# A change to a kernel

A Trainium2 kernel in Tile. Each change is traced through the code before it is run; then its result is given, and at the end why.

## The inputs

From the reference program:

~~~python
D_MODEL = 1024
BATCH = 1
SEQ = 512
DEPTH = 2
GRID_W = 64
CTX_LEN = 256
EPS = 1e-6
N_MIXERS = 4
D_MIX = D_MODEL
D_GROUP = D_MIX // N_MIXERS
A_HEADS = 4
A_DH = D_GROUP // A_HEADS
B_HEADS = 4
B_DH = D_GROUP // B_HEADS
WIN_H = 8
WIN_W = 16
C_HEADS = 4
C_DV = D_GROUP // C_HEADS
C_DK = C_DV // 2
C_GATE_RANK = 16
C_GATE_NORM = 16.0
D_HEADS = 4
D_NOPE = D_GROUP // D_HEADS
D_V = D_GROUP // D_HEADS
D_ROPE = D_NOPE // 2
ROPE_FREQS = D_ROPE // 4
ROPE_BASE = 10000.0
D_Q_RANK = 3 * D_GROUP // 4
D_KV_RANK = D_GROUP // 2
MLA_SCALE = (D_NOPE + D_ROPE) ** -0.5
Q_BLOCK = 128
CHUNK = 64
N_GROUPS = 4
EXPERTS_PER_GROUP = 8
N_EXPERTS = N_GROUPS * EXPERTS_PER_GROUP
TOP_K = 2
D_EXPERT = D_MODEL // 4
MOE_BLOCK = 256
IN_SIZES = (
    D_GROUP, D_GROUP, D_GROUP, D_GROUP, D_GROUP,
    D_GROUP, D_GROUP, D_GROUP,
    C_HEADS * C_DK, C_HEADS * C_DK, C_HEADS * C_DV, C_HEADS * C_DV,
    C_GATE_RANK, C_GATE_RANK,
    D_Q_RANK, D_KV_RANK, D_ROPE,
)
~~~

The reference program's inputs, by name, type and shape:

~~~text
x: float32 [1, 512, 1024]
c: float32 [1, 1024]
ctx: float32 [1, 256, 1024]
c_ctx: float32 [1024]
w_mod: float32 [2, 1024, 6144]
b_mod: float32 [2, 6144]
norm1_g: float32 [2, 1024]
norm2_g: float32 [2, 1024]
w_in: float32 [2, 1024, 3200]
w_out: float32 [2, 1024, 1024]
hgrn_lb_logits: float32 [2, 2, 256]
hgrn_norm_g: float32 [2, 256]
na_rpb: float32 [2, 4, 15, 31]
gla_wg_f: float32 [2, 16, 128]
gla_bg_f: float32 [2, 128]
gla_wg_b: float32 [2, 16, 128]
gla_bg_b: float32 [2, 128]
gla_norm_g: float32 [2, 256]
mla_q_norm_g: float32 [2, 192]
mla_w_uq: float32 [2, 192, 384]
mla_kv_norm_g: float32 [2, 128]
mla_w_ukv: float32 [2, 128, 512]
moe_w_rg: float32 [2, 1024, 4]
moe_b_rg: float32 [2, 4]
moe_w_re: float32 [2, 1024, 32]
moe_b_re: float32 [2, 32]
moe_w_gu: float32 [2, 32, 1024, 512]
moe_w_dn: float32 [2, 32, 256, 1024]
final_norm_g: float32 [1024]
~~~

## The kernel

This version passes the check below. Parts that the changes do not touch are left out, as marked.

~~~python
import math
from contextlib import ExitStack
import numpy as np
import concourse.bass as bass
import concourse.tile as tile
from concourse import mybir
from concourse._compat import with_exitstack
F32 = mybir.dt.float32
F32R = mybir.dt.float32r
BF16 = mybir.dt.bfloat16
I32 = mybir.dt.int32
AF = mybir.ActivationFunctionType
ALU = mybir.AluOpType
AX = mybir.AxisListType
P = 128
D = 1024
KT = 8
NT = 6
T = 768
# ... lines 20 to 27 left out
XGS = 2
EARLY = 3
YE = 3
# ... lines 31 to 33 left out
TOKS = ((256, 512), (0, 256))
def constants():
# ... lines 36 to 44 left out
    cst["masks"] = np.concatenate([ident, m_up, m_lo, half, ustrict], axis=1)
    inv = f(10000.0) ** (-np.arange(8, dtype=f) / f(8))
    t = np.arange(512)
    ang = np.stack([(t // 64).astype(f)[:, None] * inv, (t % 64).astype(f)[:, None] * inv], axis=1)
    co, si = np.cos(ang).astype(f), np.sin(ang).astype(f)
    C = np.zeros((32, 512), f)
    S = np.zeros((32, 512), f)
# ... lines 52 to 54 left out
        S[d] = si[:, a, q] * (f(-1) if part == 0 else f(1))
    cst["rope"] = np.stack([C, S], axis=0)
# ... lines 57 to 72 left out
    cst["lev"] = np.stack([u.astype(f) for u in lv] + [u.T.astype(f) for u in lv], axis=1).reshape(P, -1)
    return cst
@with_exitstack
def hybrid_kernel(ctx: ExitStack, tc: tile.TileContext, a: dict, out: bass.AP, dbg=None, stop=None):
    nc = tc.nc
    V, S, G, TE = nc.vector, nc.scalar, nc.gpsimd, nc.tensor
    def dump(name, ap, dst=None):
        if dbg is not None and name in dbg:
            nc.sync.dma_start(dbg[name] if dst is None else dst(dbg[name]), ap)
    def bc(ap, axis, n):
        dims = [list(x) for x in ap.ap]
        dims.insert(axis + 1, [0, n])
        return bass.AP(tensor=ap.tensor, offset=ap.offset, ap=dims)
    stacks = []
    sides = ["left", "right"]
    class Pools(ExitStack):
        def pool(self, name, side="left", bufs=1):
            side = sides[side == "right"]
            return self.enter_context(tc.tile_pool(name=name, bufs=bufs, side=side, reuse_waits="tile"))
        def close(self):
            if self in stacks:
                stacks.remove(self)
            if rings and rings[-1][0] is self:
# ... lines 96 to 108 left out
    cp = base.enter_context(tc.tile_pool(name="cp", bufs=1, side="left", reuse_waits="tile"))
    dr = base.enter_context(tc.tile_pool(name="dr", bufs=1, space=bass.MemoryType.DRAM))
    PHASES = dict(P=dict(pj=(2, 1), mm=(4, 1), pt=(2, 1)),
                  N=dict(sc=(2, 2), pj=(2, 1), at=(2, 1)),
# ... lines 113 to 116 left out
    def phase(name):
# ... lines 118 to 120 left out
        cur["pool"] = {t: cur["pools"].enter_context(
            tc.tile_pool(name=f"ps{name}{t}", bufs=1, space=bass.MemoryType.PSUM, reuse_waits="tile"))
# ... lines 123 to 129 left out
    def pmm():
        return psum("mm")
    def ppj():
        t = psum("pj")
        return t[:, 0, :] if len(t.shape) == 3 else t
# ... lines 135 to 143 left out
    def open_ring(n):
        p_ = pools()
        rings.append((p_, p_.pool("ring", side="right"), n))
        return p_
    def ring(shape, dtype=F32):
        _, p_, n_ = rings[-1]
        return p_.tile(shape, dtype, name="w", tag="w", bufs=n_)
    LNEXP = "natural_log_exp_and_others"
    def ln_exp():
        tc.keep_in_program_order(S.preload_act_table_set(LNEXP))
    phase("P")
    masks = cp.tile([P, 5, P], F32, name="masks")
    nc.sync.dma_start(masks, a["k_masks"].rearrange("p (m i) -> p m i", m=5))
    ident, m_up, m_lo, halves, ustr = (masks[:, n, :] for n in range(5))
    ones = cp.tile([P, P], F32, name="ones")
    V.memset(ones, 1.0)
    ones_bf = cp.tile([P, P], BF16, name="ones_bf")
    V.memset(ones_bf, 1.0)
    ustr_bf = cp.tile([P, P], BF16, name="ustr_bf")
    V.tensor_copy(ustr_bf, ustr)
    rst = cp.tile([P, T], F32, name="rst")
    V.memset(rst, 1.0)
    V.memset(rst.rearrange("p (n t) -> p n t", t=P)[:, :, 0:1], 0.0)
    eps = cp.tile([P, 1], F32, name="eps")
    V.memset(eps, EPS)
    mhalf = cp.tile([P, 1], F32, name="mhalf")
    V.memset(mhalf, -0.5)
    iota = cp.tile([P, P], F32, name="iota")
    iota_i = cp.tile([P, P], I32, name="iota_i")
    G.iota(iota_i, pattern=[[1, P]], base=0, channel_multiplier=0)
# ... lines 174 to 179 stand in the diff
    G.iota(tok1_i[:, 1], pattern=[[P, NT]], base=0, channel_multiplier=0)
    V.tensor_copy(tok1, tok1_i)
    none1 = cp.tile([P, 1], F32, name="none1")
    V.tensor_scalar(none1, tok1[:, 0, 0:1], float(T), None, op0=ALU.add)
    TBL = dr.tile([NEXP // 2, P, 40], I32, name="TBL")
    MOD = [dr.tile([2, 6 * D], F32, name=f"MOD{L}") for L in range(DEPTH)]
    XA = dr.tile([T + P, D], F32, name="XA")
    XG = dr.tile([T, D], F32, name="XG")
    NVD = dr.tile([512, 256], F32, name="NVD")
    RW = 4 * 15 * 64
    RW2 = RW + 64 * 8 + 16
    GD = dr.tile([4, P, T], F32, name="GD")
    OD = dr.tile([4, P, T], F32, name="OD")
    SHR = dr.tile([P, RW2], F32, name="SHR")
    def x_src(L, n):
        if L == 0:
            return a["ctx"][0, n * P:(n + 1) * P, :] if n < 2 else a["x"][0, (n - 2) * P:(n - 1) * P, :]
        return XA[n * P:(n + 1) * P, :]
    crow = cp.tile([16, P], F32, name="crow")
    nc.scalar.dma_start(crow[0:8], a["c"][0].rearrange("(k p) -> k p", p=P))
    nc.scalar.dma_start(crow[8:16], a["c_ctx"].rearrange("(k p) -> k p", p=P))
    S.activation(crow, crow, AF.Silu)
    cT = cp.tile([P, KT, 32], F32, name="cT")
# ... lines 203 to 206 left out
    lbt = cp.tile([P, 2, 4], F32, name="lbt")
    with nc.allow_non_contiguous_dma(reason="small"):
        nc.scalar.dma_start(lbt, a["hgrn_lb_logits"].rearrange("l d (q p) -> p l (d q)", p=P))
    lbm = cp.tile([P, 4], F32, name="lbm")
    V.tensor_tensor(lbm, lbt[:, 0], lbt[:, 1], op=ALU.max)
    V.tensor_tensor(lbt, lbt, bc(lbm, 0, 2), op=ALU.subtract)
# ... lines 213 to 215 left out
    V.tensor_tensor(lbt, lbt, bc(lbm, 0, 2), op=ALU.mult)
    lb1 = cp.tile([P, 4], F32, name="lb1")
    V.tensor_tensor(lb1, lbt[:, 0], lbt[:, 1], op=ALU.add)
    V.tensor_tensor(lb1, lb1, lbt[:, 0], op=ALU.subtract)
    llb = cp.tile([P, 2, 4], F32, name="llb")
    lz = cp.tile([P, 2, 4], F32, name="lz")
    V.tensor_copy(llb[:, 0], lb1)
    V.tensor_scalar(llb[:, 1], lb1, -1.0, 1.0, op0=ALU.mult, op1=ALU.add)
    V.tensor_scalar(lz, llb, 1e-18, -1e30, op0=ALU.is_lt, op1=ALU.mult)
    V.tensor_scalar_max(llb, llb, 1e-18)
    S.activation(llb, llb, AF.Ln)
    V.tensor_tensor(llb, llb, lz, op=ALU.add)
    llb_d = cp.tile([P, 4], F32, name="llb_d")
    V.tensor_tensor(llb_d, llb[:, 1], llb[:, 0], op=ALU.subtract)
    def mm(o, lhsT, rhs, start, stop, **kw):
        TE.matmul(o, lhsT, rhs, start=start, stop=stop, **kw)
    def rstd_of(dst, ss, n):
        S.activation(dst, ss, AF.Ln, bias=eps[0:dst.shape[0]], scale=1.0 / n)
        S.activation(dst, dst, AF.Exp, scale=-0.5)
    def rstd_col(ss, n):
        G.tensor_scalar(ss, ss, 1.0 / n, EPS, op0=ALU.mult, op1=ALU.add)
        G.tensor_tensor(ss, ss, mhalf, op=ALU.pow)
    def col_load(dst, vec, n, eng=None):
        with nc.allow_non_contiguous_dma(reason="small"):
            (eng or nc.sync).dma_start(dst, vec.rearrange("(k p) -> p k", k=n))
    def row_bcast(dst, vec):
        n = vec.shape[-1]
        src = bass.AP(tensor=vec.tensor, offset=vec.offset, ap=[[0, P], [1, n]])
        nc.sync.dma_start(dst, src)
    ABs = [cp.tile([P, 2, 2, KT], F32, name=f"AB{L}") for L in range(DEPTH)]
    AB2s = [cp.tile([P, 2, 2, KT], F32, name=f"ABb{L}") for L in range(DEPTH)]
    bmt = [cp.tile([P, P], F32, name=f"bmt{i}") for i in range(2)]
    for t_ in bmt:
        V.memset(t_, 0.0)
    def modulation(L, gs):
        for g in gs:
            cs = slice(g * 512, (g + 1) * 512)
# ... lines 253 to 256 left out
            for k in range(KT):
# ... lines 258 to 260 left out
                for j in range(4):
                    mm(pm[32 * j:32 * j + 32, 0:P], cT[:, k, :], wt[:, k % 4, j * P:(j + 1) * P], k == 0, k == KT - 1)
            mr = cp.tile([P, P], F32, name="mr", tag="mr", bufs=2)
# ... lines 264 to 268 left out
            if g == 3:
                g1 = cp.tile([P, KT], F32, name="g1", tag="g1", bufs=1)
                col_load(g1, a["norm1_g"][L], KT)
                for w in range(2):
                    V.scalar_tensor_tensor(ABs[L][:, w, 1], ABs[L][:, w, 1], 1.0, g1, op0=ALU.add, op1=ALU.mult)
            if g in (8, 9):
                g2 = cp.tile([P, P], F32, name="g2", tag="g2", bufs=1)
# ... lines 276 to 289 left out
    def mod_bcast(wk, L, v, w, tag, bufs=1):
        t = wk.tile([P, D], F32, name=tag, tag=tag, bufs=bufs)
# ... lines 292 to 294 left out
    def staged(items, *stages):
        items = [*items]
        stages = [f_ for f_ in stages if f_]
# ... lines 298 to 301 left out
    def layer(L):
        last = L == DEPTH - 1
        qt0 = 2 if last else 0
        N = NT - qt0
        q_ = slice(qt0, NT)
# ... lines 307 to 316 left out
        class Env:
# ... lines 318 to 320 left out
            def i(self, shape=(P, T), dtype=F32):
                return self.wi.tile(list(shape), dtype, name="i", tag="i", bufs=self.ni)
            def s(self, shape=(P, T), dtype=F32):
                return self.ws.tile(list(shape), dtype, name="s", tag="s", bufs=self.ns)
            def small(self, shape, nm, bufs=2, dtype=F32):
                return (self.ws or self.wi).tile(list(shape), dtype, name=nm, tag=nm, bufs=bufs)
        class Units(Env):
            nm = "u"
            def i(self, shape=(P, T), dtype=F32):
                return self.wi.tile(list(shape), dtype, name=self.nm, tag="u", bufs=self.ni)
            s = i
        def drain(*gens):
            for g_ in gens:
                for _ in g_:
                    pass
        def weave(*gens):
            st_ = [[g_, 0, n_] for g_, n_ in gens]
# ... lines 338 to 344 left out
        def take(g_, n_):
            for _ in range(n_):
                try:
                    next(g_)
# ... lines 349 to 351 left out
        def chain(*gens):
            for g_ in gens:
                yield from g_
        def norm1(E, halloc, then=None):
            n1 = pools()
            wk = n1.pool("n1p")
            hts = wk.tile([P, 4, 2 * P], F32, name="htmp")
            nh = [0]
            AB = ABs[L]
            E.h = [halloc(k) for k in range(KT)]
            xn = {}
            def fetch(n):
                xn[n] = wk.tile([P, D], F32, name=f"xn{n}")
                nc.sync.dma_start(xn[n], x_src(L, n))
            def square(n):
# ... lines 367 to 370 left out
                junk = wk.tile([P, D], F32, name="junk", tag="junk", bufs=1)
# ... lines 372 to 376 left out
            def scale(n):
                x_, ss = sss.pop(n)
                V.tensor_scalar(xn[n], x_, ss, None, op0=ALU.mult)
            def turn(n1_):
# ... lines 381 to 384 left out
                ts_ = slice(n0 * P, (n0 + 2) * P)
                for k in range(KT):
                    pt = pmm()
# ... lines 388 to 390 left out
                    if len(E.h[k]) == 1:
                        S.activation(E.h[k][0][:, ts_], pt[:, 0:2 * P], AF.Identity, bias=bi, scale=sc)
                    else:
                        tmp = hts[:, nh[0] % 4]
                        nh[0] += 1
                        S.activation(tmp, pt[:, 0:2 * P], AF.Identity, bias=bi, scale=sc)
# ... lines 397 to 400 left out
            staged(range(NT), fetch, square, scale, turn)
            n1.close()
        def split_to(hi, lo, src):
            V.tensor_copy(hi, src)
            V.tensor_tensor(lo, src, hi.bitcast(F32), op=ALU.subtract)
        def wchunk(pieces, split=True):
            raw = ring([P, KT, 256])
            o = 0
            for c0, cn in pieces:
                nc.sync.dma_start(raw[:, :, o:o + cn], w_in[:, c0:c0 + cn].rearrange("(k p) c -> p k c", p=P))
                o += cn
            if not split:
                return (raw,)
            hi = ring([P, KT, 256], F32R)
            S.activation(hi[:, :, 0:o], raw[:, :, 0:o], AF.Copy)
            lo = ring([P, KT, 256], F32R)
            V.tensor_tensor(lo[:, :, 0:o], raw[:, :, 0:o], hi[:, :, 0:o].bitcast(F32), op=ALU.subtract)
# ... lines 418 to 420 left out
        def fm(E, wt, c0, M, evac, groups=(0, 1)):
            for w in groups:
                t0, cnt = TOKS[w]
                pm = ppj()
                todo = [(k, x, y) for k in range(KT) for x, y in passes(wt, E.h)]
                for i, (k, x, y) in enumerate(todo):
                    mm(pm[0:M, 0:cnt], wt[x][:, k, c0:c0 + M], E.h[k][y][:, t0:t0 + cnt], i == 0, i == len(todo) - 1)
                evac(pm[0:M, 0:cnt], t0, cnt, w)
                yield
        def tm(E, wt, c0, n_, evac, tiles):
            for n in tiles:
                pm = ppj()
                todo = [(k, x, y) for k in range(KT) for x, y in passes(wt, E.h)]
                for i, (k, x, y) in enumerate(todo):
                    mm(pm[:, 0:n_], E.h[k][y][:, n * P:(n + 1) * P], wt[x][:, k, c0:c0 + n_], i == 0, i == len(todo) - 1)
                evac(pm[:, 0:n_], n)
# ... lines 437 to 442 left out
        def at_of(ap, blk, pos):
            n = ap.shape[-1] // blk
            return v3(ap, blk)[:, :, pos:pos + 1].to_broadcast([ap.shape[0], n, blk])
        def log_sig(dst, z, tmp):
            S.activation(tmp, z, AF.Abs)
            S.activation(tmp, tmp, AF.Exp, scale=-1.0)
            S.activation(tmp, tmp, AF.Ln, bias=1.0)
            V.scalar_tensor_tensor(dst, z, 0.0, tmp, op0=ALU.min, op1=ALU.subtract)
        def safe_att(E, hpp, dk, q, k, d, cc, qsc, gsc, att):
            for li, s in enumerate((64, 32, 16, 8, 4, 2, 1, 0)):
                eq, ek = E.s(), E.s()
                if s:
# ... lines 455 to 458 left out
                    V.tensor_tensor(v3(dd, 2 * s), v3(cc, 2 * s), at_of(cc, 2 * s, s - 1 if d == 0 else s), op=ALU.subtract)
                    sg = 1.0 if d == 0 else -1.0
                    for o_, g_, c_, w_ in ((eq, sg, qsc, q), (ek, -sg, 1.0, k)):
                        V.tensor_scalar(o_, dd, g_, 0.0, op0=ALU.mult, op1=ALU.min)
                        S.activation(o_, o_, AF.Exp, scale=gsc)
                        V.scalar_tensor_tensor(o_, o_, c_, w_, op0=ALU.mult, op1=ALU.mult)
# ... lines 465 to 468 left out
                for h in range(hpp):
                    sl = slice(h * dk, h * dk + dk)
                    for n in qtiles:
                        pa = pmm()
                        ts_ = slice(n * P, (n + 1) * P)
# ... lines 474 to 477 left out
        def recurrence(E, npt, hpp, dk, q_of, kg_of, v_of, qsc, gsc, blk, levels, gate_of, gcol, orow, safe, flag, prepared=None):
# ... lines 479 to 481 left out
            def prepare(q2, d):
# ... lines 483 to 485 left out
                V.tensor_tensor_scan(c, rst, g, 0.0, op0=ALU.mult, op1=ALU.add)
                cc = c
                if d == 1:
                    cc = g
                    V.tensor_tensor(cc, c, g, op=ALU.subtract)
# ... lines 491 to 493 left out
                if shared:
                    mid = v3(cc, P)[:, :, P // 2 - 1 if d == 0 else P // 2]
                    un = E.small([P, NT], "un")
                    V.tensor_tensor(un, end, mid, op=ALU.subtract)
# ... lines 498 to 503 left out
                    for sl in ((slice(0, 5),) if d == 0 else (slice(0, 2), slice(3, 6))):
                        S.activation(dec[:, sl], dec[:, sl], AF.Exp, scale=gsc)
                else:
                    e0, e1 = E.s(), E.s()
                    dd = e1 if d == 0 else e0
                    V.tensor_tensor(v3(dd, P), at_of(c, P, P - 1), v3(cc, P), op=ALU.subtract)
                    S.activation(e0, c if d == 0 else dd, AF.Exp, scale=gsc)
                    S.activation(e1, dd if d == 0 else cc, AF.Exp, scale=gsc)
                    S.activation(dec, end, AF.Exp, scale=gsc)
                    V.scalar_tensor_tensor(e0, e0, qsc, q, op0=ALU.mult, op1=ALU.mult)
                    (V if safe else G).tensor_tensor(e1, e1, k, op=ALU.mult)
# ... lines 515 to 522 left out
                else:
# ... lines 524 to 526 left out
                    if shared:
                        e1, e0 = kb
                q0s[q2, d] = e0
                sts[q2, d] = (e1, dec)
            def states(q2, d):
                e1, dec = sts[q2, d]
# ... lines 533 to 763 left out
        def na_project(E, nq, nk, nv):
# ... lines 765 to 784 left out
            for q2 in range(2):
                yield from fm(E, wt, q2 * P, P,
                              lambda p, t0, cnt, w, q2=q2: V.tensor_copy(perm(nk[q2][:, t0:t0 + cnt], w), nat(p, w)))
# ... lines 788 to 804 left out
        def weighted(E, sums, vs, PT, dst, src=lambda p_: p_):
            V.reciprocal(sums, sums)
            r64 = E.small([P, 2, 64], "r64", 2)
            V.tensor_copy(r64, sums.unsqueeze(2).to_broadcast([P, 2, 64]))
            po = ppo()
            for hh in range(2):
                mm(po[64 * hh:64 * hh + 64, P:2 * P], r64[:, hh], ident, True, True, skip_group_check=True)
            rs = E.small([P, P], "rs", 2)
            S.copy(rs, po[:, P:2 * P])
            for i, v_ in enumerate(vs):
                for hh in range(2):
                    mm(po[64 * hh:64 * hh + 64, 0:P], v_[:, 64 * hh:64 * hh + 64], PT[hh][:, i, :], i == 0,
                       i == len(vs) - 1, skip_group_check=True)
            V.tensor_tensor(dst, src(po[:, 0:P]), src(rs), op=ALU.mult)
        def na(E, nq, nk, nv):
# ... lines 820 to 865 left out
            def values(hp, tq):
                mx, sbs, nkey, keys = todo.pop((hp, tq))
                PT = []
# ... lines 869 to 940 left out
        def mla_qkv(E, hu, cs, c2, w_, r):
            c0, c1 = cs
            rope, wq, wk_ = w_
            swp = [p ^ 8 for p in range(32)]
# ... lines 945 to 969 left out
            for t_ in (2, 0, 1):
                if t_ == 2:
                    qr = E.s()
                for w in (0, 1):
                    t0, cnt = TOKS[w]
# ... lines 975 to 998 left out
        def mla(E, r):
            qs, ks, mv = r
            fulls, todo = {}, {}
            def scores(hp, n):
# ... lines 1003 to 1005 left out
                for hh in range(2):
                    for u0 in range(0, nkey, 512):
                        u1_ = min(u0 + 512, nkey)
# ... lines 1009 to 1020 left out
            def values(hp, n):
                mx, sbs, nkey = todo.pop((hp, n))
                PT = []
# ... lines 1024 to 1046 left out
        def hu(shape=(P, T)):
            return hp_.tile(list(shape), F32, name="h", tag="h", bufs=2 * KT)
# ... lines 1049 to 1054 left out
        def early(n0):
            for wt, c0, dst in ((ws_[0], 0, c2), (ws_[1], 0, gq), (ws_[1], P, gk)):
                if dst is not gq or n0 >= qt0:
                    ts_ = slice(n0 * P, (n0 + 2) * P)
                    pm = ppj()
                    todo = [(k, x, y) for k in range(KT) for x, y in passes(wt, E.h)]
# ... lines 1061 to 1085 left out
        fi = rp_.tile([1, 1], I32, name="fi", tag="fi", bufs=1)
        def strongest():
            fm_ = rp_.tile([P, 1], F32, name="fmax", tag="fmax", bufs=1)
            V.tensor_reduce(fm_, flags, axis=AX.X, op=ALU.max)
# ... lines 1090 to 1092 left out
            V.tensor_reduce(fx, pt[0:1, 0:P], axis=AX.X, op=ALU.max)
# ... lines 1094 to 1100 left out
        if L == 0:
            zero = E.small([P, 256], "zero", 1)
            fixed(G.memset(zero, 0.0))
            fixed(nc.gpsimd.dma_start(XA[T:T + P, :].rearrange("p (a b) -> p a b", b=256), bc(zero, 0, 4)))
        phase("N")
# ... lines 1106 to 1131 left out
        slots = list(enumerate(SLOTS[L]))
        wpools = [poolA, None, None]
        NW = sum(SLOTS[L])
        def wslot():
            i = pieces[0] % NW
            pieces[0] += 1
            for p_, n_ in slots:
                if i < n_:
                    return wpools[p_].tile([P, 2048], F32, name=f"w{p_}", tag=f"w{p_}", bufs=n_ + XGS * (p_ == 2))
                i -= n_
# ... lines 1142 to 1176 left out
        def split_chunk(raw):
# ... lines 1178 to 1180 left out
            V.tensor_tensor(lo, raw, hi.bitcast(F32), op=ALU.subtract)
# ... lines 1182 to 1184 left out
        def pacc():
            acc[0] += 1
            return pmm() if acc[0] % 5 < 3 else psc()
# ... lines 1188 to 1193 left out
        with tc.If(strong > RANGE_MAX):
# ... lines 1195 to 1220 left out
        tabp = wpools[1] = eb.pool("moew1")
        pr, ph = pools(), pools()
        wr_ = pr.pool("rout")
        wk = ph.pool("outp")
# ... lines 1225 to 1227 left out
        def x_chunk(c):
            cs = slice(c * 256, (c + 1) * 256)
            xc = wk.tile([P, N, 256], F32, name="xc", tag="xc", bufs=4 if last else 2)
            for lo, n_, src in ((0, CTXN, a["ctx"][0]), (CTXN, T - CTXN, a["x"][0] if L == 0 else XA[CTXN:T, :])):
                if lo or not last:
                    n0 = lo // P - qt0
                    nc.sync.dma_start(xc[:, n0:n0 + n_ // P], src[:, cs].rearrange("(n p) d -> p n d", p=P))
            gr = wk.tile([P, 2, len(ws), 256], F32, name="gr", tag="gr", bufs=2)
# ... lines 1236 to 1241 left out
        wr = wk.tile([P, KT, 36], F32, name="wr")
# ... lines 1243 to 1245 left out
        br = wk.tile([P, 36], F32, name="br")
# ... lines 1247 to 1249 left out
        for w in ws:
            wa[w] = wk.tile([P, KT, 36], F32, name=f"wa{w}")
            V.tensor_tensor(wa[w], wr, AB2s[L][:, w, 1, :].unsqueeze(2).to_broadcast([P, KT, 36]), op=ALU.mult)
            pm = ppt()
            for k in range(KT):
                mm(pm[0:1, 0:36], AB2s[L][:, w, 0, k:k + 1], wr[:, k, :], k == 0, k == KT - 1)
            wrow = wk.tile([1, 36], F32, name="wrow", tag="wrow", bufs=2)
            V.tensor_copy(wrow, pm[0:1, 0:36])
            mm(pm[:, 64:100], ones[0:1, :], wrow, True, True, skip_group_check=True)
            wb[w] = wk.tile([P, 36], F32, name=f"wb{w}")
            V.tensor_tensor(wb[w], pm[:, 64:100], br, op=ALU.add)
        lgp = ppo()
        lg = wr_.tile([P, N, 36], F32, name="lg")
        ssq = wk.tile([P, NT, 4], F32, name="ssq")
        ss = wk.tile([P, NT], F32, name="ss")
        nlg = [0]
        def evacuate(c, j, pm, us):
            w = 0 if j else 1
            cs = slice(c * 256, (c + 1) * 256)
            m = us.stop - us.start
            t0 = 2 * j + us.start
            ts_ = slice(t0 * P, (t0 + m) * P)
            xc, gr = xcs[c]
            tmp = wk.tile([P, 2, 256], F32, name="tmpo", tag="tmpo", bufs=2)[:, us]
            xs = xc[:, t0 - qt0:t0 - qt0 + m]
            V.tensor_tensor(tmp, pm.rearrange("p (u c) -> p u c", u=2)[:, us], bc(gr[:, 0, w], 0, m), op=ALU.mult)
# ... lines 1276 to 1280 left out
            xT = wk.tile([P, 2, 2, P], F32, name="xT", tag="xT", bufs=2)
            (S.copy if c < 3 else V.tensor_copy)(xT[:, 0:m], pt[:, 0:m * 2 * P].rearrange("p (u k t) -> p u k t", u=m, k=2))
            nc.sync.dma_start(XA[ts_, cs].rearrange("(u p) d -> p u d", u=m), xs)
            xg = xs
            if not last:
                xg = wk.tile([P, 2, 256], F32, name="xg", tag="xg", bufs=2)[:, us]
                G.tensor_tensor(xg, xs, bc(gr[:, 1, w], 0, m), op=ALU.mult)
            nc.sync.dma_start(XG[ts_, cs].rearrange("(u p) d -> p u d", u=m), xg)
            for u in range(m):
                S.activation(tmp[:, u], xs[:, u], AF.Square, accum_out=ssq[:, t0 + u, c:c + 1])
                for kk in range(2):
                    o = (t0 + u - qt0) * 36
                    mm(lgp[:, o:o + 36], xT[:, u, kk], wa[w][:, 2 * c + kk, :], nlg[0] == 0, nlg[0] == N * KT - 1,
                       skip_group_check=True)
# ... lines 1295 to 1297 left out
            js_ = slice(t0, t0 + m)
            jq = slice(t0 - qt0, t0 + m - qt0)
            V.tensor_reduce(ss[:, js_], ssq[:, js_], axis=AX.X, op=ALU.add)
            G.tensor_scalar(ss[:, js_], ss[:, js_], 1.0 / D, EPS, op0=ALU.mult, op1=ALU.add)
            G.tensor_tensor(ss[:, js_], ss[:, js_], mhalf.to_broadcast([P, m]), op=ALU.pow)
            V.tensor_tensor(lg[:, jq], lgp[:, 0:N * 36].rearrange("p (n e) -> p n e", n=N)[:, jq],
                            ss[:, js_].unsqueeze(2).to_broadcast([P, m, 36]), op=ALU.mult)
            V.tensor_tensor(lg[:, jq], lg[:, jq], bc(wb[w], 0, m), op=ALU.add)
# ... lines 1306 to 1309 left out
        for c in range(4):
# ... lines 1311 to 1313 left out
            for kh in range(2):
                if (c, kh) != (0, 0):
                    wt = split_chunk(raw)
                    raw = raw_chunk(2 * c + kh + 1)
                    n_ = min(wpre, 1)
                    prefetch(n_)
                    wpre -= n_
                for j in js:
                    for u in range(2):
                        n = 2 * j + u
                        for k in range(4):
                            for x_, y_ in ((0, 0), (0, 1), (1, 0)):
                                mm(pms[j][:, u * 256:(u + 1) * 256], osplit[KO[4 * kh + k]][y_][:, n * P:(n + 1) * P], wt[x_][:, k, :],
                                   (kh, u, k, x_, y_) == (0, 0, 0, 0, 0), (kh, u, k, x_) == (1, 1, 3, 1), skip_group_check=True)
                        if kh and c == 3:
                            evacuate(c, j, pms[j], slice(u, u + 1))
                    if kh and c < 3:
                        evacuate(c, j, pms[j], slice(0, 2))
# ... lines 1332 to 1338 left out
        xg2 = [wpools[2].tile([P, 2, D], F32, name="w2", tag="w2", bufs=SLOTS[L][2] + XGS) for _ in range(2)]
        xgs, xgx = [xg2[0][:, 0], xg2[0][:, 1], xg2[1][:, 0]], [xg2[1][:, 1]]
        NG = 3
        gate = wpools[2].tile([P, len(ws), D], F32, name="gate")
        if not last:
            dB = wpools[2].tile([P, D], F32, name="dB")
            for w, t_ in ((1, dB), (0, xgs[2])):
                row_bcast(t_, MOD[L][w, 3 * D:4 * D])
            G.tensor_tensor(dB, dB, xgs[2], op=ALU.subtract)
        for t_ in xgs + xgx:
            G.memset(t_, 0.0)
        for w in ws:
            row_bcast(gate[:, w], MOD[L][w, 5 * D:6 * D])
        if not last:
            G.tensor_tensor(gate[:, 1], gate[:, 1], gate[:, 0], op=ALU.subtract)
        prefetch(EARLY)
        def sm(shape, nm):
            return wr_.tile([P, N] + shape, F32, name=f"r_{nm}", tag=f"r_{nm}", bufs=1)
        def first_max(v, n_, nm, other):
            m_ = sm([1], f"m{nm}")
            V.tensor_reduce(m_, v, axis=AX.X, op=ALU.max)
            eq = sm([n_], f"eq{n_}")
            V.tensor_tensor(eq, v, m_.to_broadcast([P, N, n_]), op=ALU.is_equal)
            V.tensor_tensor(eq, eq, bc(iom[:, 0:n_], 0, N), op=ALU.mult)
            ix = sm([1], f"i{nm}")
            V.tensor_reduce(ix, eq, axis=AX.X, op=ALU.min)
            V.tensor_tensor(other[0], bc(iom[:, 0:n_], 0, N), ix.to_broadcast([P, N, n_]), op=other[1])
            return m_
        def in_parts(eng, v, nm):
            parts, rest = [], v
            for i in range(3):
                t_ = wr_.tile(list(v.shape), BF16, name=f"{nm}{i}")
                eng.tensor_copy(t_, rest)
                parts.append(t_)
                if i < 2:
                    r_ = wr_.tile(list(v.shape), F32, name=f"{nm}r{i}")
                    eng.tensor_tensor(r_, rest, t_, op=ALU.subtract)
                    rest = r_
            return parts
        ssp = in_parts(G, ss[:, q_], "sp")
        gl = lg[:, :, 0:4]
        pen = sm([4], "pen")
        m0 = first_max(gl, 4, "g", (pen, ALU.not_equal))
        le = sm([32], "le")
        V.scalar_tensor_tensor(le.rearrange("p n (g e) -> p n g e", g=4), pen.unsqueeze(3).to_broadcast([P, N, 4, 8]), -1e30,
                               lg[:, :, 4:36].rearrange("p n (g e) -> p n g e", g=4), op0=ALU.mult, op1=ALU.add)
        Ms = wr_.tile([P, 2, N, 32], F32, name="Ms")
        m1 = first_max(le, 32, "a", (Ms[:, 0], ALU.is_equal))
        le2 = sm([32], "le2")
        V.scalar_tensor_tensor(le2, Ms[:, 0], -1e30, le, op0=ALU.mult, op1=ALU.add)
        m2 = first_max(le2, 32, "b", (Ms[:, 1], ALU.is_equal))
        Am = wr_.tile([P, N, 32], BF16, name="Am")
        V.tensor_tensor(Am, Ms[:, 0], Ms[:, 1], op=ALU.add)
        pm = pmm()
        for n in range(N):
            mm(pm[:, n * 32:(n + 1) * 32], ustr_bf, Am[:, n], n == 0, False, skip_group_check=True)
# ... lines 1395 to 1421 stand in the diff
            V.tensor_copy(val[:, 0], pI[:, 0])
            V.tensor_tensor(val[:, 0], val[:, 0], pI[:, 1], op=ALU.add)
            V.tensor_scalar(val[:, 1], val[:, 0], 0.5, none1, op0=ALU.is_lt, op1=ALU.mult)
            V.scalar_tensor_tensor(row, val[:, 0], -1.0, val[:, 1], op0=ALU.add, op1=ALU.add)
            by_slot(pI[:, 2:5], ohs, slice(2, 5))
            summed(rs, pI[:, 2:5])
            return ohs
        def summed(dst, parts):
            V.tensor_copy(dst, parts[:, 0])
            for i in (1, 2):
                V.tensor_tensor(dst, dst, parts[:, i], op=ALU.add)
# ... lines 1433 to 1448 stand in the diff
                                        bounds_check=T - 1, oob_is_err=False)
        def rows(p_):
# ... lines 1451 to 1457 stand in the diff
        for p_ in range(1, NG):
            rows(p_)
        ex = sm([4], "ex4")
        pg = sm([1], "pg")
        V.tensor_tensor(ex, gl, m0.to_broadcast([P, N, 4]), op=ALU.subtract)
        S.activation(ex, ex, AF.Exp)
        V.tensor_reduce(pg, ex, axis=AX.X, op=ALU.add)
        e2 = wr_.tile([P, 2, N], F32, name="e2")
        zs = sm([1], "zs")
        V.tensor_tensor(le2, le, m1.to_broadcast([P, N, 32]), op=ALU.subtract)
        S.activation(le2, le2, AF.Exp)
        V.tensor_reduce(zs, le2, axis=AX.X, op=ALU.add)
        V.tensor_tensor(m2, m2, m1, op=ALU.subtract)
        S.activation(e2[:, 1], m2.rearrange("p n o -> p (n o)"), AF.Exp)
        V.memset(e2[:, 0], 1.0)
        V.reciprocal(zs, zs)
        V.reciprocal(pg, pg)
        V.tensor_tensor(e2, e2, bc(zs.rearrange("p n o -> p (n o)"), 0, 2), op=ALU.mult)
        V.tensor_tensor(zs.rearrange("p n o -> p (n o)"), e2[:, 0], e2[:, 1], op=ALU.add)
        V.reciprocal(zs, zs)
        V.tensor_tensor(zs, zs, pg, op=ALU.mult)
        gw = wr_.tile([P, 2, N], F32, name="gw")
# ... lines 1480 to 1491 stand in the diff
        NP = NEXP // 2
        A2c, B2c = AB2s[L][:, 0, 1], AB2s[L][:, 0, 0]
        def block_in(xg, rs, own):
            dg = wk.tile([P, 2, P], F32, name="dg", tag="dg", bufs=1)
            V.tensor_scalar(dg[:, 0], ident, rs, None, op0=ALU.mult)
            if not last:
                V.tensor_scalar(dg[:, 1], ident, own, None, op0=ALU.mult)
            xT = wk.tile([P, KT, P], F32, name="xT", tag="xT", bufs=2)
            for g in range(2):
                pt = ppt()
                for u in range(4):
                    ks = slice((4 * g + u) * P, (4 * g + u + 1) * P)
                    ps = pt[:, u * P:(u + 1) * P]
                    mm(ps, xg[:, ks], dg[:, 0], True, last, skip_group_check=True)
                    if not last:
                        mm(ps, dB[:, ks], dg[:, 1], False, True, skip_group_check=True)
                for u in range(4):
                    k = 4 * g + u
                    ps, bi = pt[:, u * P:(u + 1) * P], B2c[:, k:k + 1]
                    if u % 2:
                        S.activation(xT[:, k], ps, AF.Identity, bias=bi, scale=A2c[:, k:k + 1] if last else 1.0)
                    elif last:
                        V.tensor_scalar(xT[:, k], ps, A2c[:, k:k + 1], bi, op0=ALU.mult, op1=ALU.add)
                    else:
                        V.tensor_scalar(xT[:, k], ps, bi, None, op0=ALU.add)
            return xT
        def block_up(w_, xT):
            pm = pmm()
            for k in range(KT):
                for h in range(2):
                    hs = slice(64 * h, 64 * h + 64)
                    mm(pm[hs, :], xT[:, k, hs], w_[h][k // 4][:, k % 4, :], k == 0, k == KT - 1)
            ac = wk.tile([P, 256], F32, name="ac", tag="ac", bufs=1)
            S.activation(ac, pm[:, 0:256], AF.Silu)
            V.tensor_tensor(ac, ac, pm[:, 256:512], op=ALU.mult)
            return ac
        def block_act(ac):
            pt = ppo()
            for u in range(2):
                TE.transpose(pt[:, u * P:(u + 1) * P], ac[:, u * P:(u + 1) * P], ident)
            aT = wk.tile([P, 2, P], F32, name="aT", tag="aT", bufs=1)
            S.copy(aT, pt[:, 0:256].rearrange("p (a b) -> p a b", b=P))
            return aT
        def block_down(w_, aT):
            pys = []
            for c in range(2):
                py = psc()
                for k in range(2):
                    for h in range(2):
                        hs = slice(64 * h, 64 * h + 64)
# ... lines 1542 to 1548 stand in the diff
                gt = ye
                G.tensor_scalar(gt, gate[:, 1], own, None, op0=ALU.mult)
                G.tensor_tensor(gt, gt, gate[:, 0], op=ALU.add)
# ... lines 1552 to 1557 stand in the diff
        def pair(p_):
# ... lines 1559 to 1566 stand in the diff
        xT = into(0)
# ... lines 1568 to 1583 stand in the diff
                slot_weights(slot_table(wk, b, t_, r_), t_, f_, g_)
                for i_, v_ in enumerate((t_, r_.bitcast(I32), f_.bitcast(I32), g_.bitcast(I32))):
                    nc.sync.dma_start(TBL[:, :, (b - 2) * 4 + i_].rearrange("a p -> p a"), v_)
            pieces[0] = 6
            with tc.For_i(0, NP) as e:
                w_ = [[expert_part(wgu[bass.ds(e + NP * h, 1)].rearrange("o k c -> (o k) c"),
                                   wdn[bass.ds(e + NP * h, 1)].rearrange("o k c -> (o k) c"), i) for i in range(3)]
                      for h in range(2)]
                ix = wk.tile([P, 40], I32, name="ix", tag="ix", bufs=2)
                nc.sync.dma_start(ix, TBL[bass.ds(e, 1)].rearrange("o p b -> (o p) b"))
# ... lines 1594 to 1600 stand in the diff
        ea.close()
        return not halt(f"moe{L}")
    rp_ = base.enter_context(tc.tile_pool(name="rp", bufs=1, side="left", reuse_waits="tile"))
    for L in range(DEPTH):
        if not layer(L):
            base.close()
            return
    fp = pools()
    wk = fp.pool("fin")
    gf = wk.tile([P, D], F32, name="gf")
    row_bcast(gf, a["final_norm_g"])
    sss = {}
    def square(n):
        xt, o_ = (wk.tile([P, D], F32, name=n_, tag=n_, bufs=4) for n_ in ("x", "o"))
        nc.sync.dma_start(xt, x_src(DEPTH, n))
        dump(f"xb{DEPTH - 1}", xt, lambda d, n=n: d[:, n, :])
        ss = wk.tile([P, 1], F32, name="ss", tag="ss", bufs=4)
        fixed(S.activation(o_, xt, AF.Square, accum_out=ss))
        if n == 2:
            ln_exp()
        rstd_of(ss, ss, D)
        sss[n] = xt, o_, ss
    def scale(n):
        xt, o_, ss = sss.pop(n)
        fixed(V.scalar_tensor_tensor(o_, xt, ss, gf, op0=ALU.mult, op1=ALU.mult))
        nc.sync.dma_start(out[0, (n - 2) * P:(n - 1) * P, :], o_)
    staged(range(2, NT), square, scale)
# ... lines 1628 to 1634 left out
def layout(inputs):
    arrays = {n: np.ascontiguousarray(inputs[n]) for n in _INS}
    arrays["na_rpb_pad"] = np.pad(arrays.pop("na_rpb"), ((0, 0), (0, 0), (0, 0), (16, 17)))
    for k, v in constants().items():
        arrays["k_" + k] = v
    return arrays
def kernel(**inputs):
# ... lines 1642 to 1645 left out
    for name, v in layout(inputs).items():
        arrays[f"in_{name}_dram"] = v
        args[name] = nc.dram_tensor(f"in_{name}_dram", v.shape, mybir.dt.from_np(v.dtype), kind="ExternalInput").ap()
# ... lines 1649 to 1653 left out
~~~

## The check

Each version is built for the chip and then run in the instruction-level simulator with its race detector on. The run must end, and the outputs must be finite and agree with the reference within bounds. A version can fail by a data race, a semaphore race, a deadlock, NaN or inf, wrong values, a read of memory that it has not written, or a refusal by the build. The simulator fills memory that was never written with NaN and refuses most reads of bytes that still belong to an earlier tile. Tile gives a tile its slot at its first write; tiles of one tag take their slots in the order in which the code first writes them, while other ready work may be reordered; a deadlock over slots is found when the kernel is built.

## Change 1, to the kernel above

~~~diff
--- before.py
+++ after.py
@@ -174,6 +174,13 @@
     V.tensor_copy(iota, iota_i)
     iom = cp.tile([P, 32], F32, name="iom")
     V.tensor_scalar(iom, iota[:, 0:32], -64.0, None, op0=ALU.add)
+    iota1 = cp.tile([P, P], F32, name="iota1")
+    V.tensor_scalar(iota1, iota, 1.0, None, op0=ALU.add)
+    half1 = cp.tile([P, 1], F32, name="half1")
+    V.memset(half1[0:64], 0.0)
+    V.memset(half1[64:P], 1.0)
+    c128 = cp.tile([P, 1], F32, name="c128")
+    V.memset(c128, 128.0)
     tok1 = cp.tile([P, 2, NT], F32, name="tok1")
     tok1_i = cp.tile([P, 2, NT], I32, name="tok1_i")
     G.iota(tok1_i[:, 0], pattern=[[0, NT]], base=1, channel_multiplier=1)
@@ -1395,27 +1402,44 @@
         for n in range(N):
             mm(pm[:, (n + 1) * 32:(N + 1) * 32].rearrange("p (a e) -> p a e", e=32), ones_bf, bc(Am[:, n], 0, N - n),
                False, n == N - 1, skip_group_check=True)
-        slot = tabp.tile([P, 2, N], F32, name="slot")
+        code = tabp.tile([P, 2, N], F32, name="code")
+        left = tabp.tile([P, 2, N, 2], F32, name="left")
+        Mp = wr_.tile([P, 2, N, 16], F32, name="Mp")
+        V.tensor_tensor(Mp, Ms[:, :, :, 0:16], Ms[:, :, :, 16:32], op=ALU.add)
         tm2 = wr_.tile([P, 2, N, 32], F32, name="tm2", tag="oh0", bufs=1)
-        MV = tabp.tile([P, 8, 2, N, 32], BF16, name="MV")
+        pos = pm[:, 0:N * 32].rearrange("p (n e) -> p n e", n=N)
+        cn = wr_.tile([P, 32], F32, name="cn")
+        V.tensor_copy(cn, pm[:, N * 32:(N + 1) * 32])
+        mo = wr_.tile([P, 32], F32, name="mo")
+        for h in range(2):
+            V.tensor_scalar_min(mo[:, 16 * h:16 * h + 16], cn[:, 16 - 16 * h:32 - 16 * h], 64.0)
+        e1 = wr_.tile([P, N, 32], F32, name="e1")
+        u1_ = wr_.tile([P, N, 32], F32, name="u1_")
+        S.activation(u1_[:, :, 0:16], pos[:, :, 0:16], AF.Identity, bias=ones[:, 0:1])
+        S.activation(u1_[:, :, 16:32], pos[:, :, 16:32], AF.Identity, scale=-1.0, bias=c128)
+        V.tensor_tensor(e1, pos, bc(mo, 0, N), op=ALU.add)
+        MV = tabp.tile([P, 9, 2, N, 16], BF16, name="MV")
         def by_kind(eng, k0, parts):
             for k_, v_ in enumerate(parts):
-                eng.tensor_tensor(MV[:, k0 + k_], Ms, v_.unsqueeze(3).to_broadcast([P, 2, N, 32]), op=ALU.mult)
+                eng.tensor_tensor(MV[:, k0 + k_], Mp, v_.unsqueeze(3).to_broadcast([P, 2, N, 16]), op=ALU.mult)
+        V.scalar_tensor_tensor(u1_, e1, 128.0, u1_, op0=ALU.is_lt, op1=ALU.mult)
+        V.tensor_tensor(tm2, Ms, bc(u1_, 0, 2), op=ALU.mult)
+        V.tensor_reduce(code, tm2, axis=AX.X, op=ALU.add)
         by_kind(V, 0, [bc(tok1[:, i, q_], 0, 2) for i in range(2)])
         by_kind(G, 2, [bc(t_, 0, 2) for t_ in ssp])
-        V.tensor_tensor(tm2, Ms, bc(pm[:, 0:N * 32].rearrange("p (n e) -> p n e", n=N), 0, 2), op=ALU.mult)
-        V.tensor_reduce(slot, tm2, axis=AX.X, op=ALU.add)
+        G.tensor_copy(MV[:, 8], Ms[:, :, :, 16:32])
         def slot_table(wk, b, row, rs):
             pI = pmm()[:, 0:80].rearrange("p (k a) -> p k a", k=5)
-            sl_ = slot
+            lf_ = left
             if b >= 2:
-                sl_ = wk.tile([P, 2, N], F32, name="shs", tag="shs", bufs=1)
-                V.tensor_scalar(sl_, slot, float(-64 * b), None, op0=ALU.add)
+                lf_ = wk.tile([P, 2, N, 2], F32, name="shs", tag="shs", bufs=1)
+                V.tensor_scalar(lf_, left, float(-64 * (b - 1)), None, op0=ALU.add)
             ohs = []
             for r in range(2):
-                oh = wk.tile([P, N, 64], BF16, name=f"oh{r}", tag="ye" if b else f"oh{r}", bufs=YE if b else 1)
-                V.tensor_tensor(oh, bc(iota[:, 64 * (b == 1):64 * (b == 1) + 64], 0, N),
-                                sl_[:, r].unsqueeze(2).to_broadcast([P, N, 64]), op=ALU.is_equal)
+                oh = wk.tile([P, N, P], BF16, name=f"oh{r}", tag="ye" if b else f"oh{r}", bufs=YE if b else 1)
+                for o, v_ in ((oh[:, :, 0:64], lf_[:, r, :, 0]), (oh[:, :, 64:P], lf_[:, r, :, 1])) if b else ((oh, code[:, r]),):
+                    n_ = o.shape[-1]
+                    V.tensor_tensor(o, bc(iota1[:, 0:n_], 0, N), v_.unsqueeze(2).to_broadcast([P, N, n_]), op=ALU.is_equal)
                 ohs.append(oh)
             by_slot(pI[:, 0:2], ohs, slice(0, 2))
             val = wk.tile([P, 2, 16], F32, name="val", tag="val", bufs=1)
@@ -1433,16 +1457,16 @@
         def by_slot(pI, ohs, kinds):
             for r in range(2):
                 for n in range(N):
-                    for h in range(2):
-                        mm(pI[64 * h:64 * h + 64], ohs[r][:, n, :],
-                           MV[:, kinds, r, n, 16 * h:16 * h + 16], n == 0 and r == 0,
-                           n == N - 1 and r == 1, skip_group_check=True)
-        def slot_weights(ohs, row, own, gws):
-            pI = pmm()[:, 0:48].rearrange("p (k a) -> p k a", k=3)
-            by_slot(pI, ohs, slice(5, 8))
+                    mm(pI, ohs[r][:, n, :], MV[:, kinds, r, n], n == 0 and r == 0, n == N - 1 and r == 1)
+        def slot_weights(ohs, row, own, gws, swp=None):
+            pI = pmm()[:, 0:64].rearrange("p (k a) -> p k a", k=4)
+            by_slot(pI, ohs, slice(5, 9))
             V.tensor_copy(own, row)
             V.tensor_scalar(own, own, float(CTXN), None, op0=ALU.is_lt)
             summed(gws, pI)
+            if swp is not None:
+                V.scalar_tensor_tensor(swp, pI[:, 3], half1, gws, op0=ALU.not_equal, op1=ALU.mult)
+                V.tensor_tensor(gws, gws, swp, op=ALU.subtract)
         def gather(xg, row):
             return G.indirect_dma_start(out=xg, out_offset=None, in_=XG,
                                         in_offset=bass.IndirectOffsetOnAxis(ap=row, axis=0),
@@ -1451,7 +1475,7 @@
             if p_ < NEXP // 2:
                 return gather(xgs[p_ % NG], tabs[0][0][:, p_:p_ + 1])
         tabs = [[tabp.tile([P, 16], t_, name=f"{n_}{b}")
-                 for n_, t_ in (("row", I32), ("rst", F32), ("own", F32), ("gws", F32))] for b in range(2)]
+                 for n_, t_ in (("row", I32), ("rst", F32), ("own", F32), ("gws", F32), ("swp", F32))[:5 - b]] for b in range(2)]
         ohs = slot_table(wr_, 0, *tabs[0][:2])
         rows(0)
         first = fixed(G.memset(wr_.tile([P, 1], F32, name="mark"), 0.0))
@@ -1480,12 +1504,20 @@
         V.tensor_tensor(gw, e2, bc(zs.rearrange("p n o -> p (n o)"), 0, 2), op=ALU.mult)
         by_kind(V, 5, in_parts(V, gw, "gp"))
         slot_weights(ohs, tabs[0][0], *tabs[0][2:])
-        cnt = wr_.tile([P, 50], F32, name="cnt")
-        V.tensor_copy(cnt[:, 0:32], pm[:, N * 32:(N + 1) * 32])
-        V.tensor_reduce(cnt[:, 32:48], cnt[:, 0:32].rearrange("p (b a) -> p a b", b=2), axis=AX.X, op=ALU.max)
-        V.tensor_reduce(cnt[:, 48:49], cnt[:, 0:32], axis=AX.X, op=ALU.max)
+        V.tensor_scalar(e1, e1, 1873.0, None, op0=ALU.add)
+        V.tensor_tensor(tm2, Ms, bc(e1, 0, 2), op=ALU.mult)
+        V.tensor_reduce(left, tm2.rearrange("p r n (h a) -> p r n h a", h=2), axis=AX.X, op=ALU.add)
+        V.tensor_scalar(left, left, -2000.0, None, op0=ALU.add)
+        cnt = wr_.tile([P, 2, 17], F32, name="cnt")
+        V.tensor_tensor(cnt[:, 0, 0:16], cn[:, 0:16], cn[:, 16:32], op=ALU.max)
+        V.tensor_tensor(cnt[:, 1, 0:16], cn[:, 0:16], cn[:, 16:32], op=ALU.add)
+        V.tensor_scalar(cnt[:, 1, 0:16], cnt[:, 1, 0:16], 128.0, None, op0=ALU.is_gt)
+        V.scalar_tensor_tensor(cnt[:, 0, 0:16], cnt[:, 0, 0:16], 64.0, cnt[:, 1, 0:16], op0=ALU.is_gt, op1=ALU.add)
+        V.tensor_tensor(cn, cn, mo, op=ALU.add)
+        V.tensor_reduce(cnt[:, 0, 16:17], cn, axis=AX.X, op=ALU.max)
+        V.tensor_scalar(cnt[:, 0, 16:17], cnt[:, 0, 16:17], -128.0, 0.0, op0=ALU.add, op1=ALU.max)
         cnti = tabp.tile([1, 17], I32, name="cnti")
-        V.tensor_copy(cnti, cnt[0:1, 32:49])
+        V.tensor_copy(cnti, cnt[0:1, 0])
         pr.close()
         prefetch(SLOTS[L][2] - EARLY, True, first)
         wk = ec.pool("moeb")
@@ -1542,7 +1574,7 @@
                         mm(py[hs, :], aT[:, k, hs], w_[h][2][:, k, c * 512:(c + 1) * 512], k == 0, k == 1)
                 pys.append(py)
             return pys
-        def scatter(pys, row, own, g_):
+        def weighted(pys, own, g_):
             ye = wk.tile([P, D], F32, name="ye", tag="ye", bufs=YE)
             gt = gate[:, 0]
             if not last:
@@ -1552,6 +1584,8 @@
             for c in range(2):
                 cs = slice(c * 512, (c + 1) * 512)
                 V.scalar_tensor_tensor(ye[:, cs], pys[c], g_, gt[:, cs], op0=ALU.mult, op1=ALU.mult)
+            return ye
+        def scatter(ye, row):
             G.indirect_dma_start(out=XA, out_offset=bass.IndirectOffsetOnAxis(ap=row, axis=0), in_=ye, in_offset=None,
                                  bounds_check=T + P - 1, oob_is_err=True, compute_op=ALU.add)
         cregs = [nc.values_load(cnti[0:1, p_:p_ + 1], min_val=0, max_val=T) for p_ in range(NP + 1)]
@@ -1559,8 +1593,8 @@
             return [loaded[6 * p_ + h:6 * p_ + 6:2] for h in range(2)] if p_ >= 0 else None
         def into(p_, b=0):
             return block_in(xgx[0] if b else xgs[p_ % NG], *(tabs[b][i][:, p_:p_ + 1] for i in (1, 2)))
-        def out_of(w_, ac, p_, b):
-            scatter(block_down(w_, block_act(ac)), *(tabs[b][i][:, p_:p_ + 1] for i in (0, 2, 3)))
+        def tab(b, p_, i):
+            return tabs[b][i][:, p_:p_ + 1]
         slot_weights(slot_table(wk, 1, *tabs[1][:2]), tabs[1][0], *tabs[1][2:])
         if halt(f"route{L}"):
             return False
@@ -1568,16 +1602,19 @@
         for p_ in range(NP):
             prefetch(max(0, min(6 * p_ + NW, 3 * NEXP) - len(loaded)), False)
             w_ = pair(p_)
-            with tc.If(cregs[p_] > 64):
-                gather(xgx[0], tabs[1][0][:, p_:p_ + 1])
-            ac = block_up(w_, xT)
+            xT_, ac = xT, block_up(w_, xT)
             rows(p_ + NG)
             if p_ + 1 < NP:
                 xT = into(p_ + 1)
-            out_of(w_, ac, p_, 0)
-            with tc.If(cregs[p_] > 64):
-                out_of(w_, block_up(w_, into(p_, 1)), p_, 1)
-        with tc.If(cregs[NP] > 128):
+            ye = weighted(block_down(w_, block_act(ac)), tab(0, p_, 2), tab(0, p_, 3))
+            with tc.If(cregs[p_] > 0):
+                y2 = weighted(block_down(w_[::-1], block_act(block_up(w_[::-1], xT_))), tab(0, p_, 2), tab(0, p_, 4))
+                G.tensor_tensor(ye, ye, y2, op=ALU.add)
+                with tc.If(cregs[p_] > 1):
+                    gather(xgx[0], tab(1, p_, 0))
+                    scatter(weighted(block_down(w_, block_act(block_up(w_, into(p_, 1)))), tab(1, p_, 2), tab(1, p_, 3)), tab(1, p_, 0))
+            scatter(ye, tab(0, p_, 0))
+        with tc.If(cregs[NP] > 64):
             for b in range(2, 12):
                 t_ = wk.tile([P, 16], I32, name="ti", tag="ti", bufs=1)
                 r_, f_, g_ = (wk.tile([P, 16], F32, name=n_, tag=n_, bufs=1) for n_ in ("ri", "tf", "gi"))
@@ -1594,7 +1631,7 @@
                 for b in range(10):
                     gather(xgs[b % 2], ix[:, 4 * b:4 * b + 1])
                     r_, f_, g_ = (ix[:, 4 * b + i:4 * b + i + 1].bitcast(F32) for i in (1, 2, 3))
-                    scatter(block_down(w_, block_act(block_up(w_, block_in(xgs[b % 2], r_, f_)))), ix[:, 4 * b:4 * b + 1], f_, g_)
+                    scatter(weighted(block_down(w_, block_act(block_up(w_, block_in(xgs[b % 2], r_, f_)))), f_, g_), ix[:, 4 * b:4 * b + 1])
         ew.close()
         ec.close()
         eb.close()
~~~

### Trace

1. The diff, hunk by hunk.
- Constants: new `iota1` [P,P], `half1` [P,1], `c128` [P,1] in `cp`.
- Routing: `slot` becomes `code` and `left`. New `Mp`, `cn`, `mo`, `e1`, `u1_`. PSUM `pm` is read through `pos` by ScalarE and VectorE. `MV` becomes [P,9,2,N,16]. `oh` widens to [P,N,128].
- `by_slot`: one matmul over 128 partitions. `slot_weights` takes 4 kinds and `swp`.
- `tabs[0]` has 5 tiles, `tabs[1]` has 4.
- `left`, `cnt` [P,2,17] and `cnti` are recomputed.
- `scatter` splits into `weighted` (tag "ye") and `scatter`.
- Pair loop: nested `tc.If`, `ye` live across it, threshold 64, and the `For_i` call adapted.

2. Slot code for block 0. Pair a is expert A=a and B=a+16, with counts cA and cB. `mo` for A is min(cB,64), and for B it is min(cA,64). `u1_` is pos+1 for A and 128−pos for B, kept when `e1` = pos+mo < 128. `iota1` runs 1..128, so A fills partitions from 0 upward and B from 127 downward.
- Can they collide? With cA=100, cB=50, A keeps pos<78 (codes 1..78) and B keeps pos<64, all 50 (codes 79..128).
- With cA=cB=100, each keeps 64.
- In general A's top code is min(cA,128−min(cB,64)) and B's lowest is 129−min(cB,128−min(cA,64)). These stay disjoint in all four cases. Dropped tokens get code 0, which matches no `iota1` value.

3. `left`. `e1`+1873, masked by `Ms`, summed over 16 per half, minus 2000, gives pos+mo−127 for the token's own half and −2000 for the other. Overflow token pos+mo=128 gives 1, which matches `iota1[:,0]`. Block 1 takes values 1..64. Block b≥2 subtracts 64(b−1), so b=2 takes 65..128 and b=11 takes 641..704. The largest value is 767+64−127=704 at most, so the range is covered. `code` is reduced from `tm2` before `tm2` is rewritten, and `left` is written before `slot_table(wk, 1, ...)`. Block 0 only binds `lf_ = left` without reading it.

4. `MV` and the matmul. `Mp` selects the pair column. A token with both choices in one pair has them under different r and different slots, so each (slot, pair) element receives one term. Kinds 0..1 and 2..4 come from `by_kind`, 5..7 from `gw`, and 8 from the GpSimd copy of `Ms[...,16:32]`; all nine are written before use. The rhs `MV[:, kinds, r, n]` is [P,k,16] against `pI` [128,k,16], both operands bf16.
- In `slot_table` the second `by_slot` opens with `start=True` on the same bank. The Trainium skill, PSUM — Partial Sum Buffer, states that this clears bits and not data. Kinds 0..1 are complete and already read into `val` by then.
- `skip_group_check=True` is dropped. Each group now runs start to stop with nothing interleaved, and the first is closed by `n == N - 1 and r == 1` before the second opens. The group check itself is not printed.

5. Swap weights. `pI[:,3]` is 1 for a B token. `swp` = (isB ≠ `half1`)·`gws`, and `gws` loses `swp`. `block_up` applies `w_[h]` to partition half h, so an A token above partition 63 gets weight only in the swapped pass with `w_[::-1]`. `summed(gws, pI)` reads kinds 0..2 only. Empty slots have `gws`=0, so `swp`=0. The `scalar_tensor_tensor` has one PSUM tensor input, one SBUF tensor input and an SBUF pointer scalar, all starting at partition 0. For b≥1 `swp` is None and the halves match the experts by construction.

6. PSUM readers of `pm`. ScalarE reads `pos` twice and VectorE reads `pm` for `cn` and `e1`, in one bank. Is this a collision? The Trainium skill, PSUM — Partial Sum Buffer, counts read against read as one. All four reads go through the single tile `pm`, outside any critical section, and Tile serialises same-bank pairs of two engines within a tensor. `cn` is now copied early, so `pm` is released sooner than before.

7. Branch counts. `cnt[:,0,a]` = (max>64) + (sum>128).
- Swap is needed exactly when a kept token crosses the middle, which requires max>64.
- Overflow: cA>64 with cB≤64 overflows when cA+cB>128. With both above 64 the sum exceeds 128 as well. Sum>128 implies max>64, so the value 2 is the overflow case and `> 1` is right.
- `cnt[:,0,16]` = max(cn+mo)−128, clamped at 0, which equals the largest `left`. `> 64` is right, and the value lies in 0..T.
- All 17 columns of `cnt[:,0]` are written before `cnti` reads them. Column 16 of `cnt[:,1]` is never read.

8. Tag "xT", bufs=2. On trip p, `xT_` (tile p) is now read again inside the `If`, while `xT` (tile p+1) is written before it and read on trip p+1. Both slots are held on entry. The inner branch calls `into(p_, 1)`, which allocates a third "xT" tile. Previously tile p was released after `block_up`, which left one slot free. Now the third tile needs the slot of tile p.
- The last read of tile p is `block_up(w_[::-1], xT_)`, in the outer `If` body and ahead of the inner `If`.
- Tile p was allocated and written outside the block, and an `If` is scheduled as one discrete unit. Is its slot returned inside the block, after that last read, or only at the block's end?
- If at the end, the third tile waits for tile p (released after the block) or tile p+1 (released on the next trip), and neither comes first. That is a slot deadlock at build, on trip 0.
- If inside, the order swap-read, release, write is consistent.
- In program order, the last read precedes the new write, so the printed lines contain no cycle by themselves.

9. Tag "ye", YE=3. `ye` stays live across the block, `y2` dies at the GpSimd add, and the inner `weighted` takes a third slot. Three slots suffice even with no reuse inside the block. Earlier holders (the block 1 `oh` tiles and the previous trip's `ye`) have all their readers before the block. The widened `oh` is 6·128·2=1536 bytes, under the 4096-byte slot. "ac", "aT" and "dg" (bufs=1) are consumed before the next allocation on each path.

10. Scatter order. The inner scatter and `scatter(ye, ...)` both accumulate into `XA`. The Trainium skill, DMA: Bandwidth & Descriptors, warns that unordered accumulates lose writes. Both name the DRAM tile `XA` as destination, so Tile's write-after-write dependency orders them. Could one scatter repeat a row?
- A token routed to both A and B of the same pair occupied two partitions of one scatter before the change too, one per half.
- `row` is computed by the unchanged lines, and the lines of `tok1` and the expert layout that could separate such rows are not printed. This point is neither created nor removed by the change.

11. Space. `MV` shrinks from 6144 to 3456 bytes. `oh1` doubles to 1536 bytes (the slot of `oh0` already had them for `tm2`), and the new `wr_` tiles add about 2.5 KiB. The total cannot be formed.

12. Weighing. The arithmetic, operands and first writes close in steps 2 to 7. The riskiest new access is `into(p_, 1)` in the inner branch, which needs the slot of `xT_`. It is closed on the printed lines by `block_up(w_[::-1], xT_)` standing earlier in the same block as the last read. If that release is deferred to the block's end, the build would report a deadlock. The forecast is a pass, with that deadlock as the main alternative and a space refusal second.

Verdict before the run: it passes the check (chance of passing: 57 in 100).

### Result

The version deadlocked.

~~~text
DeadlockException: Deadlock detected!
Tile g2_20882 (needed by I-20883, InstMemset from kernel.py::283) is waiting for a slot of tag 'g2' (without tag= or offset=, a tile's tag is its name) of pool 'cp' (bufs=1); all of that tag's slots are held by g2_20648.
Tile w0_12710 (needed by I-12711, InstDMACopy from kernel.py::1157) is waiting for a slot of tag 'w0' (without tag= or offset=, a tile's tag is its name) of pool 'moea' (bufs=2); all of that tag's slots are held by w0_5171, w0_5173.
Tile w1_12714 (needed by I-12715, InstDMACopy from kernel.py::1157) is waiting for a slot of tag 'w1' (without tag= or offset=, a tile's tag is its name) of pool 'moew1' (bufs=6); all of that tag's slots are held by w1_11065, w1_11217, w1_11297, w1_11449, w1_11529, w1_11673.
Tile w2_12921 (needed by I-12922, InstDMACopy from kernel.py::1157) is waiting for a slot of tag 'w2' (without tag= or offset=, a tile's tag is its name) of pool 'moew2' (bufs=11); all of that tag's slots are held by w2_11949, w2_11950, w2_11963, w2_11965, w2_11967, w2_12175, w2_12177, w2_12179, w2_12181, w2_12183, w2_12185.
Tile xT_12637 (needed by I-12588, BassTileConditionalBlock from kernel.py::1610) is waiting for a slot of tag 'xT' (without tag= or offset=, a tile's tag is its name) of pool 'moeb' (bufs=2); all of that tag's slots are held by xT_12488, xT_12541.
If the tiles on a line above must be live at the same time, raise bufs= for their tag or give some of them another tag.
  line 1687, in kernel: with tile.TileContext(nc) as tc:
~~~

## Trying a fix

Step 8 found it, as release at the block's end. `xT_12488` and `xT_12541` fill the two slots of 'xT'; `xT_12637`, needed by conditional block I-12588 at line 1610, is the inner `into(p_, 1)` tile. One slot must be free on entry; moving `into(p_ + 1)` costs no space.

~~~diff
--- before.py
+++ after.py
@@ -1605,6 +1605,4 @@
             xT_, ac = xT, block_up(w_, xT)
             rows(p_ + NG)
-            if p_ + 1 < NP:
-                xT = into(p_ + 1)
             ye = weighted(block_down(w_, block_act(ac)), tab(0, p_, 2), tab(0, p_, 3))
             with tc.If(cregs[p_] > 0):
@@ -1615,4 +1613,6 @@
                     scatter(weighted(block_down(w_, block_act(block_up(w_, into(p_, 1)))), tab(1, p_, 2), tab(1, p_, 3)), tab(1, p_, 0))
             scatter(ye, tab(0, p_, 0))
+            if p_ + 1 < NP:
+                xT = into(p_ + 1)
         with tc.If(cregs[NP] > 64):
             for b in range(2, 12):
~~~

On entry to the block only tile p holds an 'xT' slot, so the inner tile takes the other; tile p+1 is first written after both can be released. `rows(p_ + NG)` fills `xgs[p_ % NG]`, which the later `into(p_ + 1)` does not read. The patch adds no space. Tag 'ye' needs all three slots inside the block, its count exactly. A hidden space refusal or a fault in the routing arithmetic remains the main risk, and a pass is likelier. Chance of passing: 77 in 100.

The patched version passed the check.

The run confirms the slot count at the block's entry; the patched version was not run on a chip. The patch cures the fault for the check and keeps the change. It gives up building the next pair's input before the block. `bufs=3` for "xT" would keep that, for 4096 bytes a partition, untested.

## Why change 1 failed

The message names the conditional block as the one that waits: it needs a slot for the tile allocated in it before it can start, and an outside tile that it reads stays held until it ends. Before the change, the last read of tile p was `ac = block_up(w_, xT)`, ahead of the block. Tile p's slot was therefore free when `into(p_, 1)` in the `If` asked for one.

On a chip. The build stops while the instructions are being ordered, so no program exists and nothing reaches a chip.

The trace in hindsight. Step 8 counted three tiles on two slots and noted that "an `If` is scheduled as one discrete unit", but then let "the printed lines contain no cycle by themselves" decide. Step 12 called the access "closed on the printed lines".

Both rested on a tile written outside the block giving its slot back inside it, which was left unchecked. Program order within a block placed as one unit frees nothing before its entry. Step 9 tested "ye" by the stricter count ("even with no reuse inside the block"); "xT" fails that count.

One smaller correction. Step 10 said that lines which could keep such rows apart are not printed, but the printed routing settles it: `pen` masks `le` to one group of 8 experts, and a and a+16 lie in different groups. The case of one token with both experts of a pair, also considered in step 4, cannot arise.

To carry over. When a change moves a read of an outside tile into a `tc.If` that also allocates a tile of the same tag, count the slots at the block's entry. The slots suffice when the outside tiles read inside, the tiles live across and the inside tiles together fit `bufs`, counted with no reuse inside the block and with no credit for an outside tile's last read inside the block. Inside tiles can follow one another in a slot: the patched version allocates "ac" (`bufs=1`) twice within this block.
